# A change to a kernel

A Trainium2 kernel in Tile for eight cores. Each change is traced through the code before it is run; then its result is given, and at the end why.

## The inputs

From the reference program:

~~~python
D_MODEL = 1024
BATCH = 1
SEQ = 256
DEPTH = 2
MLSTM_HEADS = 4
MLSTM_QK_DIM = 64
MLSTM_V_DIM = 128
MLSTM_CONV = 4
MLSTM_CHUNK = 64
DSA_HEADS = 8
DSA_HEAD_DIM = 64
DSA_LATENT = 128
IDX_HEADS = 8
IDX_DIM = 32
IDX_TOPK_MAX = 256
QUERY_BLOCK = 128
REL_BUCKETS = 32
REL_MAX_DIST = 128
D_FF = 2816
N_EXPERTS = 8
TOP_K = 2
D_FF_EXPERT = 3584
MOE_BLOCK = 256
N_DENSE = (DEPTH + 1) // 2
N_MOE = DEPTH // 2
DN_ALPHA = (2 * DEPTH) ** 0.25
DN_BETA = (8 * DEPTH) ** -0.25
LN_EPS = 1e-5
A_QK = 2 * MLSTM_HEADS * MLSTM_QK_DIM
A_V = MLSTM_HEADS * MLSTM_V_DIM
A_GATE = 2 * MLSTM_HEADS
B_Q = DSA_HEADS * DSA_HEAD_DIM
I_Q = IDX_HEADS * IDX_DIM
PROJ_SIZES = (A_QK, A_V, A_V, A_GATE, B_Q, DSA_LATENT, I_Q, IDX_DIM, IDX_HEADS, D_MODEL, D_MODEL)
D_IN_PROJ = sum(PROJ_SIZES)
kernel_name = 'hybrid_mlstm_dsa_moe_deepnorm'
_drawn_inputs = setup_float32
def setup_float32(seed: int = 0) -> dict:
    key = jax.random.key(0)
    ks = jax.random.split(key, 24)
    nrm = lambda k, shape, sc: jax.random.normal(k, shape, jnp.float32) * sc
    D = D_MODEL
    gate_bias = jnp.stack([nrm(ks[3], (DEPTH, MLSTM_HEADS), 0.1),
                           3.0 + nrm(ks[4], (DEPTH, MLSTM_HEADS), 0.5)], axis=1)
    return {
        'x': nrm(ks[0], (BATCH, SEQ, D), 1.0),
        'w_in': nrm(ks[1], (DEPTH, D, D_IN_PROJ), D ** -0.5),
        'mlstm_conv_w': nrm(ks[2], (DEPTH, MLSTM_CONV, A_QK), MLSTM_CONV ** -0.5),
        'mlstm_gate_bias': gate_bias,
        'mlstm_norm_g': 1.0 + nrm(ks[5], (DEPTH, A_V), 0.02),
        'dsa_kv_norm_g': 1.0 + nrm(ks[6], (DEPTH, DSA_LATENT), 0.02),
        'dsa_w_uk': nrm(ks[7], (DEPTH, DSA_HEADS, DSA_HEAD_DIM, DSA_LATENT), DSA_HEAD_DIM ** -0.5),
        'dsa_w_uv': nrm(ks[8], (DEPTH, DSA_HEADS, DSA_LATENT, DSA_HEAD_DIM), DSA_LATENT ** -0.5),
        'rel_bias': nrm(ks[9], (REL_BUCKETS, DSA_HEADS), 0.5),
        'w_branch_a': nrm(ks[10], (DEPTH, A_V, D), A_V ** -0.5 * DN_BETA),
        'w_branch_b': nrm(ks[11], (DEPTH, B_Q, D), B_Q ** -0.5 * DN_BETA),
        'w_out': nrm(ks[12], (DEPTH, D, D), D ** -0.5 * DN_BETA),
        'ln_g': 1.0 + nrm(ks[13], (DEPTH, 2, D), 0.02),
        'ln_b': nrm(ks[14], (DEPTH, 2, D), 0.02),
        'dense_w_gate': nrm(ks[15], (N_DENSE, D, D_FF), D ** -0.5),
        'dense_w_up': nrm(ks[16], (N_DENSE, D, D_FF), D ** -0.5),
        'dense_w_down': nrm(ks[17], (N_DENSE, D_FF, D), D_FF ** -0.5 * DN_BETA),
        'router_w': nrm(ks[18], (N_MOE, D, N_EXPERTS), D ** -0.5),
        'expert_w_gate': nrm(ks[19], (N_MOE, N_EXPERTS, D, D_FF_EXPERT), D ** -0.5),
        'expert_w_up': nrm(ks[20], (N_MOE, N_EXPERTS, D, D_FF_EXPERT), D ** -0.5),
        'expert_w_down': nrm(ks[21], (N_MOE, N_EXPERTS, D_FF_EXPERT, D), D_FF_EXPERT ** -0.5 * DN_BETA),
    }
def setup_float32(seed=0):
    import zlib
    import numpy as np
    out = dict(_drawn_inputs(seed))
    spreads = {}
    factors = {'mlstm_norm_g': 8.0, 'dsa_kv_norm_g': 8.0, 'rel_bias': 2.688}
    for name, (base, spread) in spreads.items():
        noise = np.random.default_rng([zlib.crc32(name.encode()), seed]).standard_normal(out[name].shape)
        drawn = base * np.exp(spread * noise) if base else spread * noise
        out[name] = __import__('jax').numpy.asarray(drawn.astype(out[name].dtype))
    for name, factor in factors.items():
        out[name] = (out[name] * factor).astype(out[name].dtype)
    return out
def setup_inputs():
    return {k: jnp.asarray(v).astype(jnp.bfloat16) for k, v in setup_float32(0).items()}
~~~

## The kernel

This version passes the check below. Parts that the changes do not touch are left out, as marked.

~~~python
import math
import numpy as np
import ml_dtypes
from concourse import mybir
import concourse.bass as bass
from concourse.kernels.custom_comms.mesh import tile_mesh_einops_device, tile_mesh_allgather_device, tile_mesh_reducescatter_device, tile_mesh_alltoall_device
F32 = mybir.dt.float32
F32R = mybir.dt.float32r
BF = mybir.dt.bfloat16
U32 = mybir.dt.uint32
ACT = mybir.ActivationFunctionType
ALU = mybir.AluOpType
AX = mybir.AxisListType
C8 = ("core_a", "core_b", "hbm")
G = [list(range(8))]
ALPHA = (2 * 2) ** 0.25
EPS = 1e-5
NEG = -1e30
O_QK, O_V, O_O, O_IF, O_BQ, O_BC, O_GA, O_GB = 0, 512, 1024, 1536, 1544, 2056, 2480, 3504
N_CH = 14
CAP = 112
def input_shard_spec():
# ... lines 23 to 51 left out
def kernel(tc, ins, outs):
# ... lines 53 to 67 left out
    e32 = np.tile(np.eye(32, dtype=np.float32), (4, 1))
# ... lines 69 to 75 left out
    iota = np.tile(np.arange(256, dtype=np.float32), (128, 1))
    e32t = np.zeros((128, 128), np.float32)
    e32t[0:32] = e32.T
    iota8 = np.tile(np.arange(8, dtype=np.float32), (128, 1))
# ... lines 80 to 91 left out
    with st:
# ... lines 93 to 95 left out
        wk = st.enter_context(tc.sbuf_pool(name="wk", bufs=1))
        ring = st.enter_context(tc.sbuf_pool(name="ring", bufs=1))
        pp = st.enter_context(tc.psum_pool(name="pp", bufs=8))
        dp = st.enter_context(tc.tile_pool(name="dp", bufs=1, space=bass.MemoryType.DRAM))
        PE = mybir.EngineType.PE
        def PS(name="ps", dt=F32, tag="ps"):
            return pp.tile([128, 512 if dt == F32 else 1024], dt, name=tag, tag=tag, bufs={"ps": 6, "pt": 2}[tag])
        def W(shape, dt, name, bufs=1):
            return wk.tile(shape, dt, name=name, tag=name, bufs=bufs)
        def gate_on(d_, after):
            if after is not None:
                tc.add_manual_dep(d_.ins, after.ins.name, mybir.DependencyInfo(mybir.DependencyClass.Sync, mybir.DependencyReason.DATA), reason="prefetch pacing")
            return d_
        def order(i_, d_):
            tc.add_manual_dep(i_.ins, d_.ins.name, mybir.DependencyInfo(mybir.DependencyClass.NoSync, mybir.DependencyReason.DATA), reason="order")
            return i_
        wz = cp.tile([128, 512], BF, name="wz")
        nc.vector.memset(wz[:], 0.0)
        def warm(k, tag="pt"):
            ps = PS(tag=tag)
            for _ in range(k):
                nc.tensor.matmul(ps[:], lhsT=wz[:, 0:128], rhs=wz[:], start=True, stop=True)
        def load_layer(l, w, part, after=None, first=None, part2=None):
            def dma(**kw):
                return gate_on(nc.sync.dma_start(**kw), after)
            win = ins["w_in"][l].rearrange("(k p) c -> p k c", p=128)
            def ld(nm, shape, src):
                t = lw.tile(shape, BF, name=nm, tag=nm, bufs=1)
                dma(out=t[:], in_=src)
                w[nm] = t
                return t
            if part == 0:
                if part2 != "rest":
                    ld("wk", [128, 8, 40], win[:, :, O_BC + 384:O_BC + 424])
                if part2 == "wk":
                    return
                ld("wi", [128, 8, 256], win[:, :, O_BC + 128:O_BC + 384])
                if first is not None:
                    first()
            elif part == 1:
                tv = lw.tile([128, 8, 258], BF, name="wt", tag="wt")
                w["wt"] = tv
                wif = lw.tile([128, 8, 8], BF, name="wif", tag="wif")
                dma(out=wif[:], in_=win[:, :, O_IF:O_IF + 8])
                dma(out=tv[:, :, 0:128], in_=win[:, :, bass.ds(head * 128 + O_V, 128)])
                dma(out=tv[:, :, 128:256], in_=win[:, :, O_BC:O_BC + 128])
                nc.gpsimd.tensor_copy(tv[:, :, 256:257], wif[:, :, bass.ds(head, 1)])
                nc.gpsimd.tensor_copy(tv[:, :, 257:258], wif[:, :, bass.ds(head + 4, 1)])
            else:
                if part2 != "rest":
                    tq = lw.tile([128, 8, 128], BF, name="wqk", tag="wqk")
                    w["wqk"] = tq
                    dma(out=tq[:, :, 0:64], in_=win[:, :, bass.ds(head * 64, 64)])
                    dma(out=tq[:, :, 64:128], in_=win[:, :, bass.ds(head * 64 + 256, 64)])
                if part2 == "qk":
                    return
                ld("wbq", [128, 8, 64], win[:, :, bass.ds(pid * 64 + O_BQ, 64)])
                ld("wuk", [64, 128], ins["dsa_w_uk"][l, 0])
                ld("wo", [128, 8, 128], win[:, :, bass.ds(head * 128 + O_O, 128)])
                ld("wga", [128, 8, 128], win[:, :, bass.ds(pid * 128 + O_GA, 128)])
                ld("wgb", [128, 8, 128], win[:, :, bass.ds(pid * 128 + O_GB, 128)])
                ld("wuv", [128, 64], ins["dsa_w_uv"][l, 0])
                ld("wba", [128, 4, 128], ins["w_branch_a"][l].rearrange("(h p) c -> p h c", p=128))
                t = lw.tile([128, 8, 128], BF, name="wbb", tag="wbb", bufs=1)
                dma(out=t[0:64], in_=ins["w_branch_b"][l].rearrange("(h p) c -> p h c", p=64))
                w["wbb"] = t
# ... lines 162 to 164 left out
        tabw = cp.tile([1, 1], F32, name="tabw")
# ... lines 166 to 168 left out
        cbs = cp.tile([128, 512], BF, name="cbs")
        nc.sync.dma_start(out=cbs[:], in_=t_cb[:, :])
        def make_ik4(w, behind=None):
            ik4 = lw.tile([128, 8, 4, 32], BF, name="ik4", tag="ik4")
            for j in range(4):
                i_ = (nc.gpsimd if j % 2 or behind is not None else nc.vector).tensor_copy(ik4[:, :, j, :], w["wk"][:, :, 0:32])
                if behind is not None:
                    order(i_, behind)
            w["ik4"] = ik4
        L = {}
        load_layer(0, L, 0, part2="wk")
        make_ik4(L)
        xn = wk.tile([128, 2, 1024], BF, name="xn", tag="evac0")
        for b in range(2):
            nc.sync.dma_start(out=xn[:, b], in_=ins["x"][0, b * 128:(b + 1) * 128])
        cas = cp.tile([128, 176], F32, name="cas")
        nc.scalar.dma_start(out=cas[:], in_=t_ca[:, :])
        E32 = cas[:, 0:32]
        HM = cas[:, 32:48].rearrange("p (g h) -> p g h", g=2)
        E32T = cas[0:32, 48:176]
        identb = cbs[:, 0:128]
        BMASK = cbs[:, 128:384].rearrange("p (g h q) -> p g h q", g=2, h=4)
        flipb = cbs[:, 384:512]
        ic = cp.tile([32, 256], BF, name="ic")
        mc = cp.tile([128, 256], BF, name="mc")
        cfs = cp.tile([128, 512], F32, name="cfs")
        cms = cp.tile([128, 392], F32, name="cms")
        identf = cfs[:, 0:128]
        ONES = cfs[:, 128:256]
        UPPER = cfs[:, 256:384]
        AVG = cfs[:, 384:512]
        SUP = cms[:, 0:128]
        IOTA = cms[:, 128:384]
        IOTA8 = cms[0:32, 384:392]
        vec = W([76, 128], BF, "vec")
        gb = cp.tile([128, 4], BF, name="gb")
        kg = cp.tile([128, 2, 128], BF, name="kg")
# ... lines 206 to 208 left out
        def load_wout(l, t=None, qs=range(4), after=None):
            if t is None:
                t = ring.tile([128, 8, 1024], BF, name="wout", tag="wout")
            src = ins["w_out"][l].rearrange("(k p) d -> p k d", p=128)
            for q in qs:
                gate_on(nc.sync.dma_start(out=t[:, 2 * q:2 * q + 2, :], in_=src[:, 2 * q:2 * q + 2, :]), after)
            return t
        def first_():
            nc.sync.dma_start(out=cfs[:], in_=t_cf[:, :])
            nc.sync.dma_start(out=mc[:], in_=t_mc[bass.ds(half, 1)].rearrange("o s t -> (o s) t"))
            nc.sync.dma_start(out=kg[:].rearrange("p l c -> p (l c)"), in_=ins["dsa_kv_norm_g"].rearrange("(o l) c -> o (l c)", o=1).broadcast_to([128, 256]))
# ... lines 220 to 233 left out
        XTs = [xp.tile([128, 256, 8], BF, name=f"xT{i}") for i in range(2)]
# ... lines 235 to 248 left out
        gbf = cp.tile([128, 4], F32, name="gbf")
        nc.gpsimd.tensor_copy(gbf[:], gb[:])
        epst = cp.tile([128, 4], F32, name="epst")
        nc.gpsimd.memset(epst[:, 0:2], EPS)
        nc.gpsimd.memset(epst[:, 2:4], -0.5)
        mhalf = cp.tile([128, 32], F32, name="mhalf")
        nc.gpsimd.memset(mhalf[:], -0.5)
        onesb = cp.tile([1, 128], F32, name="ones1")
        nc.gpsimd.memset(onesb[:], 1.0)
        avgn = cp.tile([128, 2], F32, name="avgn")
        nc.gpsimd.memset(avgn[:, 0:1], -1.0 / 1024.0)
        nc.gpsimd.memset(avgn[:, 1:2], 1.0 / 1024.0)
        epsc = cp.tile([1, 1], F32, name="epsc")
        nc.gpsimd.memset(epsc[:], EPS / (ALPHA * ALPHA))
        onesB = cp.tile([128, 128], BF, name="onesB")
        nc.gpsimd.memset(onesB[:], 1.0)
        supB = cp.tile([128, 128], BF, name="supB")
        vecT = cp.tile([128, 76], F32, name="vecT")
        LNG = vecT[:, 0:32].rearrange("p (l a k) -> p l a k", l=2, a=2)
        LNB = vecT[:, 32:64].rearrange("p (l a k) -> p l a k", l=2, a=2)
        hank = cp.tile([128, 2, 256], BF, name="hank")
        dgcs = {}
        bvds = []
        def tables():
# ... lines 273 to 281 left out
            bvd = dp.tile([512], BF, name="bvd")
            nc.scalar.dma_start(out=bvd[:], in_=bvr[:])
            bvds.append(bvd)
        def hankel():
            bvd = bvds[0]
            for b in range(2):
                base = bvd[128 - 128 * b:]
                src = bass.AP(tensor=base.tensor, offset=base.offset, ap=[[1, 128], [1, 256]])
                nc.sync.dma_start(out=hank[:, b, :], in_=src)
        def make_dgc(l, after):
            dgc = lw.tile([128, 4, 128], F32R, name="dgc", tag="dgc")
            for j in range(4):
                c = 64 + l * 4 + j
                gate_on(nc.gpsimd.tensor_scalar(dgc[:, j, :], identf, vecT[:, c:c + 1], None, ALU.mult), after)
            return dgc
        wout = ring.tile([128, 8, 1024], BF, name="wout", tag="wout")
        dgu = ring.tile([128, 2, 8, 352], BF, name="dgu", tag="s0")
        dd = ring.tile([128, 3, 1024], BF, name="dd", tag="s1")
        rw = cp.tile([128, 8, 8], BF, name="rw")
        def load_gu(a_, nm_, after):
                gate_on(nc.sync.dma_start(out=dgu[:, a_], in_=ins[nm_][0].rearrange("(k p) f -> p k f", p=128)), after)
        def load_down(after):
            for d_ in (
                nc.sync.dma_start(out=dd[:, 0:2, :], in_=ins["dense_w_down"][0, 0:256, :].rearrange("(f p) d -> p f d", p=128)),
                nc.sync.dma_start(out=dd[0:96, 2, :], in_=ins["dense_w_down"][0, 256:352, :]),
            ):
                gate_on(d_, after)
        def rpow(out, in_):
            n = out.shape[1]
            nc.gpsimd.tensor_tensor(out, in_, epst[:, 0:n], ALU.add)
            nc.gpsimd.tensor_tensor(out, out, epst[:, 2:2 + n], ALU.pow)
        def rhs_all(x, kt):
            return x[:, :, kt]
        def lhs_blk(x, kt, b):
            return x[:, b * 128:(b + 1) * 128, kt]
# ... lines 317 to 319 left out
        SLOTS = ["s2", "s3", "s4", "s5", "s0", "s1", ((lw, "wi", 2048), (lw, "wt", 2064), (wk, "evac1", 2048)), "wout"]
        chunks = []
        def load_small(after):
            gate_on(nc.sync.dma_start(out=rw[:], in_=ins["router_w"][0].rearrange("(k p) e -> p k e", p=128)), after)
            gate_on(nc.sync.dma_start(out=cms[:], in_=t_cm[:, :]), after)
            nc.gpsimd.tensor_copy(supB[:], SUP)
        n_piece = [0]
        def load_pieces(k, after=None):
            for _ in range(k):
                c, q = divmod(n_piece[0], 3)
                if c >= N_CH:
                    return
                n_piece[0] += 1
                if q == 0:
                    chunks.append([])
                tag = SLOTS[c % len(SLOTS)]
                if isinstance(tag, str):
                    if q == 0:
                        big = ring.tile([128, 3, 2048], BF, name="chunk", tag=tag)
                        chunks[c] = [big[:, i, :] for i in range(3)]
                    t = chunks[c][q]
                else:
                    pool, nm, pad = tag[q]
                    t = pool.tile([128, pad], BF, name="piece", tag=nm)[:, 0:2048]
                    chunks[c].append(t)
                if q < 2:
                    d_ = nc.sync.dma_start(out=t.rearrange("p (k f) -> p k f", k=8), in_=(e_g, e_u)[q][:, :, c * 256:(c + 1) * 256])
                else:
                    d_ = nc.sync.dma_start(out=t.rearrange("p (f d) -> p f d", f=2), in_=e_d[:, c])
                gate_on(d_, after)
        def mixer(l, w, X, hp, wout, mid=lambda a: None):
            with tc.manual_schedule(engines={mybir.EngineType.Activation}):
                return mixer_(l, w, X, hp, wout, mid)
        def mixer_(l, w, X, hp, wout, mid):
# ... lines 354 to 358 left out
            RX = F32 if hp else BF
# ... lines 360 to 376 left out
                        nc.tensor.matmul(psw[0:32, 0:8], lhsT=own[:, s, :, kt], rhs=w["wk"][:, kt, 32:40], start=(i == 0), stop=(i == n - 1))
# ... lines 378 to 417 left out
            def rx(nm, tag=None):
                if not hp:
                    return w[nm]
                t = wk.tile(list(w[nm].shape), F32, name=nm + "r", tag=tag or nm + "r")
                nc.gpsimd.tensor_copy(t[:], w[nm][:])
                return t
# ... lines 424 to 430 left out
            def token(b):
                for kt in range(8):
                    nc.tensor.matmul(ptk[b][:, 0:258], lhsT=lhs_blk(xh, kt, b), rhs=w["wt"][:, kt, :], start=(kt == 0), stop=(kt == 7))
# ... lines 434 to 453 left out
            ckv = wk.tile([128, 2, 128], RX, name="ckv", tag="ckv")
            ck0 = wk.tile([128, 2, 128], RX, name="ck0", tag="ck0")
# ... lines 456 to 463 left out
            bq = wk.tile([64, 256], RX, name="bq", tag="bq")
# ... lines 465 to 489 left out
            ql = wk.tile([128, 256], RX, name="ql", tag="ql")
# ... lines 491 to 493 left out
            ckT = wk.tile([128, 256], RX, name="ckT", tag="ckT")
# ... lines 495 to 504 left out
            va = wk.tile([128, 2, 129], RX, name="va", tag="va")
# ... lines 506 to 531 left out
            qT = wk.tile([64, 128], RX, name="qT", tag="qT")
            kT = wk.tile([64, 256], RX, name="kT", tag="kT")
# ... lines 534 to 543 left out
            P = W([128, 2, 256], F32, "P")
            mx = W([128, 2], F32, "mx")
            sm = W([128, 2], F32, "sm")
            PT = wk.tile([128, 3, 128], RX, name="PT", tag="rl")
            Pn = P if hp else wk.tile([128, 2, 256], BF, name="Pn", tag="th")
# ... lines 549 to 561 left out
            nc.tensor.matmul(psM[:, 0:256], lhsT=onesB[:], rhs=dM[:].unsqueeze(1).broadcast_to([128, 2, 128]), start=True, stop=False)
            nc.tensor.matmul(psM[:, 0:256], lhsT=identb, rhs=mc[:], start=False, stop=True)
            wT = W([128, 2, 128], F32, "wT")
            for kb in range(2):
# ... lines 566 to 573 left out
            def gate_mm(a, kts=range(8)):
                if psg[a] is None:
                    psg[a] = PS(tag="pt")
                for kt in kts:
                    nc.tensor.matmul(psg[a][:, 0:256], lhsT=w[("wga", "wgb")[a]][:, kt, :], rhs=rhs_all(xh, kt), start=(kt == 0), stop=(kt == 7))
            def gate(a):
                nc.scalar.activation(tg[:, a, :], psg[a][:, 0:256], ACT.Tanh, scale=0.5)
            for b in range(2):
                with hi_():
                    psT = PS("ps", RX)
                    for kb in range(b + 1):
                        nc.tensor.transpose(psT[:, kb * 128:(kb + 1) * 128], Pn[:, b, kb * 128:(kb + 1) * 128], identx)
                    nc.scalar.activation(PT[:, b:2 * b + 1, :], psT[:, 0:(b + 1) * 128].rearrange("p (a t) -> p a t", t=128), ACT.Copy)
                if not hp:
                    gate_mm(0, (range(0, 4), range(4, 6))[b])
            sw = wk.tile([128, 2, 128], RX, name="sw", tag="sw")
# ... lines 590 to 598 left out
            nc.scalar.activation(to[:], pso[:, bass.ds(half * 128, 128)], ACT.Tanh, scale=0.5)
            nc.gpsimd.tensor_scalar(to[:], to[:], 1.0, vecT[:, 72 + l:73 + l], ALU.add, ALU.mult)
            with hi_():
                psO = PS()
# ... lines 603 to 605 left out
                ol = wk.tile([128, 256], RX, name="ol", tag="ol")
                nc.scalar.activation(ol[:], psO[:, 0:256], ACT.Copy)
            ns = W([128, 4], F32, "ns")
            bs = W([128, 6], F32, "bs")
# ... lines 610 to 613 left out
            nc.vector.bn_aggr(mv[:], bs[:])
            nc.vector.scalar_tensor_tensor(ns[:, 1:2], ns[:, 0:1], EPS, mv[:, 1:2], ALU.mult, ALU.add)
            nc.gpsimd.tensor_tensor(ns[:, 2:3], ns[:, 1:2], mhalf[:, 0:1], ALU.pow)
            hn = wk.tile([128, 128], F32, name="hn", tag="da")
            nc.vector.tensor_scalar(hn[:], psn[:, 0:128], mv[:, 0:1], ns[:, 2:3], ALU.subtract, ALU.mult)
            with hi_():
                psy = PS()
                nc.tensor.matmul(psy[0:nb, 0:256], lhsT=wuv[:], rhs=ol[:], start=True, stop=True)
                ybs = wk.tile([nb, 256], BF, name="ybs", tag="ybs")
                nc.scalar.activation(ybs[:], psy[0:nb, 0:256], ACT.Copy)
                if hp:
                    nc.vector.tensor_tensor(ybs[64:128, :], psy[64:128, 0:256], ybs[64:128, :], ALU.subtract)
                ybA = wk.tile([nb, 8, 256], BF, name="ybA", tag="ybA")
                tile_mesh_allgather_device(tc, ybA[:], ybs[:], "R p t -> S p R t", replica_groups=G)
            if hp:
                gate_mm(0)
# ... lines 630 to 638 left out
            yas = wk.tile([128, nS, 128], BF, name="yas", tag="yas")
            if hp:
                ya = W([128, 128], F32, "ya")
                nc.vector.tensor_tensor(ya[:], psh[:, 0:128], to[:], ALU.mult)
                nc.scalar.activation(yas[:, 0, :], ya[:], ACT.Copy)
                nc.vector.tensor_tensor(yas[:, 1, :], ya[:], yas[:, 0, :], ALU.subtract)
            else:
                nc.vector.tensor_tensor(yas[:, 0, :], psh[:, 0:128], to[:], ALU.mult)
            yaA = wk.tile([128, 8, nS, 128], BF, name="yaA", tag="yaA")
            tile_mesh_allgather_device(tc, yaA[:], yas[:], "R p s t -> S p R s t", replica_groups=G, stream="ya")
            gate(1)
            if hp:
# ... lines 651 to 654 left out
            for h in range(8):
                f_ = nc.tensor.matmul(psBb[:, 0:256], lhsT=w["wbb"][0:nb, h, :], rhs=ybA[:, h, :], start=(h == 0), stop=(h == 7))
                if h == 0:
                    mid("merge", f_)
            nc.vector.scalar_tensor_tensor(mb[:], tg[:, 1, :], 1.0, psBb[:, 0:256], ALU.add, ALU.mult)
            psA = PS()
            for h in range(4):
                for s in range(nS):
                    f_ = nc.tensor.matmul(psA[:, 0:256], lhsT=w["wba"][:, h, :], rhs=yaA[:, 2 * h:2 * h + 2, s, :], start=(h == 0 and s == 0), stop=(h == 3 and s == nS - 1))
                    if h == 0 and s == 0:
                        mid("merge2", f_)
            nc.vector.scalar_tensor_tensor(ma[:], tg[:, 0, :], 1.0, psA[:, 0:256], ALU.add, ALU.mult)
            mg = wk.tile([128, 8, nS, 32], BF, name="mg", tag="mg")
            mav, mbv = (t[:].rearrange("p (r t) -> p r t", r=8) for t in (ma, mb))
            if hp:
                nc.vector.tensor_tensor(ma[:], ma[:], mb[:], ALU.add)
                nc.scalar.activation(mg[:, :, 0, :], mav, ACT.Copy)
                mid("mg", nc.vector.tensor_tensor(mg[:, :, 1, :], mav, mg[:, :, 0, :], ALU.subtract))
            else:
                nc.vector.tensor_tensor(mg[:, :, 0, :], mav, mbv, ALU.add)
            mgO = wk.tile([128, 8, nS, 32], BF, name="mgO", tag="mgO")
            tile_mesh_alltoall_device(tc, mgO[:].rearrange("p r s t -> p r (s t)"), mg[:].rearrange("p r s t -> p r (s t)"), replica_groups=G)
            warm(6)
            m = nS * 32
            z_ = []
            for h in range(2):
                psZ = PS()
                for c in range(4):
                    cb = 4 * h + c
                    for kt in range(8):
                        f_ = nc.tensor.matmul(psZ[:, c * m:(c + 1) * m], lhsT=(wout[0] if l else wout)[:, kt, cb * 128:(cb + 1) * 128], rhs=mgO[:, kt, :, :], start=(kt == 0), stop=(kt == 7))
                        if cb == 0 and kt == 0:
                            mid("wout", f_)
                v = psZ[:, 0:4 * m].rearrange("p (c s t) -> p s t c", c=4, t=32)
                z_.append([v[:, k] for k in range(nS)])
            return z_, own
        def cols(h):
            return lambda t: t[:, :, 4 * h:4 * h + 4]
        pow_ = []
        def layer_norm(parts, xr, coef, l, a, nm, final=False, post=None, stat=None):
            z = W([128, 32, 8], F32, "z")
            st_ = W([128, 2, 32], F32, "st")
            zj = W([128, 32, 8], F32, "zj")
            psa = PS()
            psm = PS()
            nc.tensor.matmul(psa[0:32, 2:3], lhsT=onesb[0:1, 0:32], rhs=epsc[:], start=True, stop=False)
            for h in range(2):
                piece = cols(h)
                cur = xr
                for p_ in parts[h]:
                    f_ = nc.vector.scalar_tensor_tensor(piece(z), p_, coef / ALPHA, piece(cur), ALU.mult, ALU.add)
                    cur = z
                nc.scalar.activation(piece(zj), piece(z), ACT.Square)
                nc.vector.tensor_reduce(st_[:, h, :], piece(z), axis=AX.X, op=ALU.add)
                for c in range(4 * h, 4 * h + 4):
                    nc.tensor.matmul(psa[0:32, 0:2], lhsT=z[:, :, c], rhs=avgn[:], start=False, stop=False)
                for c in range(4 * h, 4 * h + 4):
                    nc.tensor.matmul(psa[0:32, 2:3], lhsT=zj[:, :, c], rhs=avgn[:, 1:2], start=False, stop=(c == 7))
                if h:
                    if stat is not None:
                        stat(f_)
                    for k in range(2):
                        nc.tensor.matmul(psm[:, 0:32], lhsT=AVG, rhs=st_[:, k, :], start=(k == 0), stop=(k == 1))
            warm(2 if final else 3)
            sa = W([32, 4], F32, "sa")
            with tc.high_priority():
                nc.vector.tensor_copy(sa[:, 0:3], psa[0:32, 0:3])
                sa_ = nc.vector.scalar_tensor_tensor(sa[:, 3:4], sa[:, 1:2], sa[:, 0:1], sa[:, 2:3], ALU.mult, ALU.add)
                pow_.append(nc.gpsimd.tensor_tensor(sa[:, 3:4], sa[:, 3:4], mhalf[0:32, 0:1], ALU.pow))
                dg = W([32, 32], F32, "dg")
                nc.vector.tensor_scalar(dg[:], identf[0:32, 0:32], sa[:, 3:4], None, ALU.mult)
            psd = PS()
            nc.tensor.matmul(psd[:, 0:32], lhsT=ONES[0:32, :], rhs=dg[:], start=True, stop=True)
            if post is not None:
                post()
            def bt(t, n=8):
                return t.unsqueeze(2).broadcast_to([128, 32, n])
            def bk(t):
                return t.unsqueeze(1).broadcast_to([128, 32, t.shape[1]])
            order(nc.vector.tensor_tensor(z[:], z[:], bt(psm[:, 0:32]), ALU.subtract), sa_)
            nc.vector.tensor_tensor(z[:], z[:], bk(LNG[:, l, a, :]), ALU.mult)
            if final:
                o = []
                for h in range(2):
                    hs = slice(4 * h, 4 * h + 4)
                    t = W([128, 32, 4], BF, "of%d" % h)
                    z_ = nc.vector.tensor_tensor(z[:, :, hs], z[:, :, hs], bt(psd[:, 0:32], 4), ALU.mult)
                    if h:
                        order(z_, t_)
                    t_ = nc.vector.tensor_tensor(t[:], z[:, :, hs], bk(LNB[:, l, a, hs]), ALU.add)
                    o.append(t)
                return o
            nc.vector.tensor_tensor(z[:], z[:], bt(psd[:, 0:32]), ALU.mult)
            xo = xp.tile([128, 32, 8], F32, name=nm, tag={"x1": "xa", "x2": "xb", "x3": "xa"}[nm])
            nc.vector.tensor_tensor(xo[:], z[:], bk(LNB[:, l, a, :]), ALU.add)
            return xo
        def gather_x(xo, dst):
            xs = W([128, 2, 256], BF, "xs")
            xf = xo[:].rearrange("p t k -> p (t k)")
            nc.scalar.activation(xs[:, 0], xf, ACT.Copy)
            nc.vector.tensor_tensor(xs[:, 1], xf, xs[:, 0], ALU.subtract)
            for s in range(2):
                tile_mesh_allgather_device(tc, dst[s][:].rearrange("p (R t) k -> p R (t k)", R=8), xs[:, s], "R p f -> S p R f", replica_groups=G, stream="x%d" % s)
            return dst
        glu_n = [0]
        def glu_tmp():
            k = glu_n[0] % 2
            glu_n[0] += 1
            tags = (("ma", "ql", "z"), ("mb", "ckT", "zj"))[k]
            return [wk.tile([128, 256], F32, name=nm, tag=t) for nm, t in zip(("th2", "s1", "hf"), tags)]
        def glu(psg, psu, hT, np_, N, lo):
            th, s1, h = glu_tmp()
            nc.scalar.activation(th[0:np_, 0:N], psg, ACT.Tanh, scale=0.5)
            nc.vector.scalar_tensor_tensor(s1[0:np_, 0:N], th[0:np_, 0:N], 1.0, psg, ALU.add, ALU.mult)
            nc.vector.scalar_tensor_tensor(h[0:np_, 0:N], s1[0:np_, 0:N], 0.5, psu, ALU.mult, ALU.mult)
            nc.scalar.activation(hT, h[0:np_, 0:N], ACT.Copy)
            nc.vector.tensor_tensor(lo, h[0:np_, 0:N], hT, ALU.subtract)
        L1 = {}
        wout1 = []
        def mid0(where, f_):
            if where == "sel":
                gate_on(nc.sync.dma_start(out=L["wbb"][64:128], in_=ins["w_branch_b"][0].rearrange("(h p) c -> p h c", p=64)), f_)
                load_wout(0, wout, range(3), f_)
            elif where == "merge2":
                load_wout(0, wout, range(3, 4), f_)
            elif where == "mg":
                load_gu(0, "dense_w_gate", f_)
            elif where == "wout":
                load_gu(1, "dense_w_up", f_)
                load_layer(1, L1, 0, f_)
        def mid1(where, f_):
            if where == "own":
                load_wout(1, wout1[0], range(1, 4), f_)
                load_small(f_)
                load_pieces(5, f_)
            elif where == "sel":
                load_pieces(3, f_)
            elif where == "merge":
                load_pieces(1, f_)
            elif where == "wout":
                load_pieces(5, f_)
        def early1(f_):
            wout1[0] = load_wout(1, qs=range(1), after=f_)
# ... lines 798 to 801 left out
        hTs = wk.tile([128, 2, 3, 256], BF, name="hTs", tag="yaA")
        fs = [128, 128, 96]
        for f in range(3):
# ... lines 805 to 807 left out
            for (pt, wt) in ((psg, 0), (psu, 1)):
                for s in range(2):
                    for kt in range(8):
                        i = s * 8 + kt
                        f_ = nc.tensor.matmul(pt[0:n, 0:256], lhsT=dgu[:, wt, kt, f * 128:f * 128 + n], rhs=rhs_all(X1[s], kt), start=(i == 0), stop=(i == 15))
                        if not wout1:
                            load_down(f_)
                            load_layer(1, L1, 1, f_)
                            load_layer(1, L1, 2, f_)
                            load_pieces(2, f_)
                            wout1.append(None)
            glu(psg[0:n, 0:256], psu[0:n, 0:256], hTs[0:n, 0, f, :], n, 256, hTs[0:n, 1, f, :])
        red = [W([128, 32, 4], F32, "redf%d" % h) for h in range(2)]
        with tc.manual_schedule(engines={mybir.EngineType.Pool}):
            for hf in range(2):
                ev = wk.tile([128, 8, 32, 4], F32, name="ev", tag="evac%d" % hf)
                psW = [PS(), PS()]
                def dense_down(c2, ff):
                    for c in range(2):
                        cb = hf * 4 + c2 * 2 + c
                        for f in ff:
                            for s in range(2):
                                nc.tensor.matmul(psW[c2][:, c * 256:(c + 1) * 256], lhsT=dd[0:fs[f], f, cb * 128:(cb + 1) * 128], rhs=hTs[0:fs[f], s, f, :], start=(c == 0 and f == 0 and s == 0), stop=(c == 1 and f == 2 and s == 1))
                if hf == 0:
                    for c2 in range(2):
                        dense_down(c2, (0, 1))
                for c2 in range(2):
                    dense_down(c2, (2,) if hf == 0 else (0, 1, 2))
                    dst = ev[:, :, :, c2 * 2:(c2 + 1) * 2].rearrange("p S t c -> p (S t) c")
                    src = psW[c2][:].rearrange("p (c m) -> p m c", c=2)
                    if c2 == 0:
                        nc.scalar.activation(dst, src, ACT.Copy)
                    else:
                        nc.vector.tensor_copy(dst, src)
                rv = wk.tile([128, 8, 128], F32, name="rv", tag=("ybA","rv1")[hf])
                tile_mesh_alltoall_device(tc, rv[:], ev[:].rearrange("p S t c -> p S (t c)"), replica_groups=G, stream="rs%d" % hf)
                nc.vector.tensor_reduce(red[hf][:].rearrange("p t c -> p (t c)"), rv[:].rearrange("p R n -> p n R"), axis=AX.X, op=ALU.add)
        warm(18)
        x2 = layer_norm([[red[h][:]] for h in range(2)], x1, 1.0, 0, 1, "x2", post=lambda: warm(12), stat=early1)
        X2 = gather_x(x2, XTs)
        pm, _ = mixer(1, L1, X2, False, wout1, mid1)
        x3 = layer_norm(pm, x2, 0.5, 1, 0, "x3", post=lambda: warm(4))
        x3b = W([128, 32, 8], BF, "x3b")
        nc.scalar.activation(x3b[:], x3[:], ACT.Copy)
        psR = PS()
        for kt in range(8):
            nc.tensor.matmul(psR[0:32, 0:8], lhsT=x3b[:, :, kt], rhs=rw[:, kt, :], start=(kt == 0), stop=(kt == 7))
        xN = wk.tile([128, 2, 1024], BF, name="xN", tag="ybA")
        with tc.high_priority():
# ... lines 857 to 872 left out
            nc.vector.tensor_tensor(g2[:], o1[:], o2[:], ALU.subtract)
            nc.vector.tensor_tensor(o1[:], o1[:], o2[:], ALU.add)
            ga = W([32, 8], F32, "ga")
            nc.vector.scalar_tensor_tensor(ga[:], g2[:], dl[:, 1:2], o1[:], ALU.mult, ALU.add)
        gA = W([128, 2, 8], F32, "gA")
        tile_mesh_allgather_device(
            tc, gA[:].rearrange("p j e -> p (j e)"), ga[:], "R (i j) e -> S (R i) (j e)",
            sizes={"i": 16, "j": 2}, replica_groups=G, stream="x1")
        pst = PS("ps", BF)
        for kt in range(8):
            nc.tensor.transpose(pst[0:32, kt * 128:(kt + 1) * 128], x3b[:, :, kt], identb)
        x3n = W([32, 1024], BF, "nat")
        for h in range(2):
            nc.scalar.activation(x3n[:, h * 512:(h + 1) * 512], pst[0:32, h * 512:(h + 1) * 512], ACT.Copy)
        tile_mesh_allgather_device(
            tc, xN[:].rearrange("p j d -> p (j d)"), x3n[:], "R (i j) d -> S (R i) (j d)",
            sizes={"i": 16, "j": 2}, replica_groups=G, stream="x0")
        warm(9)
        msk = W([128, 2], F32, "msk")
        mskb = W([128, 2], BF, "mskb")
        gate = W([128, 2], F32, "gate")
        with tc.high_priority():
            f_ = nc.vector.tensor_scalar(mskb[:], gA[:, :, bass.ds(pid, 1)].rearrange("p j o -> p (j o)"), 0.0, None, ALU.is_gt)
            nc.vector.tensor_copy(msk[:], mskb[:])
        load_pieces(24 - n_piece[0], f_)
        nc.gpsimd.tensor_copy(gate[:], gA[:, :, bass.ds(pid, 1)].rearrange("p j o -> p (j o)"))
        psp = PS()
# ... lines 900 to 909 left out
        cnt = W([1, 1], mybir.dt.int32, "cnt")
        nc.vector.tensor_tensor(cnt[:], pos[0:1, 2:3], pos[0:1, 3:4], ALU.add)
        cntv = nc.values_load(cnt[0:1, 0:1], min_val=0, max_val=256)
        def gather_tokens(s0, n, nm):
            xg = wk.tile([128, 8, n], BF, name="xg" + nm, tag="xg" + nm)
            per = 512 // n if n <= 128 else 2
            for k0 in range(0, 8, per):
                kn = min(per, 8 - k0)
                psx = PS()
                for k in range(kn):
                    for j in range(2):
                        nc.tensor.matmul(psx[:, k * n:(k + 1) * n], lhsT=xN[:, j, (k0 + k) * 128:(k0 + k + 1) * 128], rhs=Pm[:, j, s0:s0 + n], start=(j == 0), stop=(j == 1))
                nc.vector.tensor_copy(xg[:, k0:k0 + kn, :], psx[:, 0:kn * n].rearrange("p (k n) -> p k n", n=n))
            return xg
        hTa = [wk.tile([128, 2, 128], BF, name="hTa%d" % i, tag="hTa%d" % i) for i in range(2)]
        for t_ in hTa:
            nc.gpsimd.memset(t_[:, :, CAP:128], 0.0)
        def gate_up(ch, xg, n, hT):
            fn = 2 if 4 * n <= 512 else 1
            for f0 in range(0, 2, fn):
                psg = PS()
# ... lines 931 to 938 left out
                nc.scalar.activation(th[:, 0:m], psg[:, 0:m], ACT.Tanh, scale=0.5)
                nc.vector.scalar_tensor_tensor(s1[:, 0:m], th[:, 0:m], 1.0, psg[:, 0:m], ALU.add, ALU.mult)
                nc.vector.scalar_tensor_tensor(hv, s1[:, 0:m].rearrange("p (f n) -> p f n", n=n), 0.5, psg[:, m:2 * m].rearrange("p (f n) -> p f n", n=n), ALU.mult, ALU.mult)
        def down(ch, hT, psY, first, last, ms):
            for fi in range(2):
                for mi, (m0, mn) in enumerate(ms):
                    for cc in range(2):
                        nc.tensor.matmul(psY[mi][cc][0:mn, :], lhsT=hT[:, fi, m0:m0 + mn], rhs=ch[2][:, fi * 1024 + cc * 512:fi * 1024 + (cc + 1) * 512], start=(first and fi == 0), stop=(last and fi == 1))
# ... lines 947 to 950 left out
        def slots(s0, n):
# ... lines 952 to 956 left out
            gs = W([128, 1], F32, "gs")
            nc.vector.tensor_tensor(gs[0:n, :], g_[0:n, 0:1], g_[0:n, 1:2], ALU.add)
            psp2 = PS("ps", BF)
            for j in range(2):
                nc.tensor.transpose(psp2[0:n, j * 128:(j + 1) * 128], Pm[:, j, s0:s0 + n], identb)
            PmT = W([128, 256], BF, "PmT")
            nc.scalar.activation(PmT[0:n, :], psp2[0:n, 0:256], ACT.Copy)
            return gs, PmT
        gs, PmT = slots(0, CAP)
        psY = [[PS(tag="pt"), PS(tag="pt")]]
        for c in range(N_CH + 1):
            if c < N_CH:
                load_pieces(3 * (c + 1) - n_piece[0])
                gate_up(chunks[c], xg, CAP, hTa[c % 2])
            if c:
                down(chunks[c - 1], hTa[(c - 1) % 2], psY, c == 1, c == N_CH, [(0, 128)])
        ysb = [wk.tile([128, 512], BF, name="ysb%d" % c, tag=("yaA", "P")[c]) for c in range(2)]
        for h in range(2):
            hs = slice(256 * h, 256 * h + 256)
            nc.scalar.activation(ysb[0][0:CAP, hs], psY[0][0][0:CAP, hs], ACT.Copy, scale=gs[0:CAP, :])
            nc.vector.tensor_scalar(ysb[1][0:CAP, hs], psY[0][1][0:CAP, hs], gs[0:CAP, :], None, ALU.mult)
        evs = [wk.tile([128, 8, 16, 2, 4], BF, name="ev%d" % h, tag="evac%d" % h) for h in range(2)]
        def scatter(ysb, PmT, n, add):
            for c2 in range(4):
                psZ = PS()
                for c in range(2):
                    cb = c2 * 2 + c
                    nc.tensor.matmul(psZ[:, c * 256:(c + 1) * 256], lhsT=ysb[cb // 4][0:n, (cb % 4) * 128:(cb % 4 + 1) * 128], rhs=PmT[0:n, :], start=True, stop=True)
                for c in range(2):
                    dst = evs[c2 // 2][:, :, :, :, c2 % 2 * 2 + c].rearrange("p R i j -> p R j i")
                    src = psZ[:, c * 256:(c + 1) * 256].rearrange("p (j R i) -> p R j i", j=2, R=8)
                    if add:
                        nc.vector.tensor_tensor(dst, src, dst, ALU.add)
                    elif c == 0:
                        nc.scalar.activation(dst, src, ACT.Copy)
                    else:
                        nc.vector.tensor_copy(dst, src)
        scatter(ysb, PmT, CAP, False)
        sched.close()
        with tc.If(cntv > CAP):
# ... lines 997 to 1000 left out
            def zero(first):
                for mi, (m0, mn) in enumerate(ms):
                    for cc in range(2):
                        nc.tensor.matmul(psY2[mi][cc][0:mn, :], lhsT=wz[:, 0:mn], rhs=wz[:, 0:512], start=first, stop=not first)
            zero(True)
            with tc.For_i(0, N_CH, 1) as c:
                t = ring.tile([128, 3, 2048], BF, name="chunk", tag="s2")
# ... lines 1008 to 1012 left out
                gate_up(t, xg2, n2, hT)
                down(t, hT, psY2, False, False, ms)
            zero(False)
            for mi, (m0, mn) in enumerate(ms):
                gs2, PmT2 = slots(CAP + m0, mn)
                for c in range(2):
                    nc.vector.tensor_scalar(ysb[c][0:mn, :], psY2[mi][c][0:mn, :], gs2[0:mn, :], None, ALU.mult)
                scatter(ysb, PmT2, mn, True)
        red = []
        rvb = wk.tile([128, 2, 8, 128], BF, name="rvb", tag="rv1")
        sched2 = contextlib.ExitStack()
        sched2.enter_context(tc.manual_schedule(engines={PE}))
        warm(11)
        for h in range(2):
            rv = rvb[:, h]
            tile_mesh_alltoall_device(tc, rv, evs[h][:].rearrange("p S i j c -> p S (i j c)"), replica_groups=G, stream="rs%d" % h)
            psr = PS()
            for r in range(8):
                nc.tensor.matmul(psr[:, 0:128], lhsT=identb, rhs=rv[:, r, :], start=(r == 0), stop=(r == 7))
            red.append(psr[:, 0:128].rearrange("p (t c) -> p t c", c=4))
        of = layer_norm([[red[h]] for h in range(2)], x3, 1.0, 1, 1, "xo", final=True)
        for h in range(2):
            pst = PS("ps", BF)
            for kt in range(4):
                nc.tensor.transpose(pst[0:32, kt * 128:(kt + 1) * 128], of[h][:, :, kt], identb)
            on = wk.tile([32, 512], BF, name="on%d" % h, tag=("nat", "uq")[h])
            if h == 0:
                nc.scalar.activation(on[:], pst[0:32, 0:512], ACT.Copy)
            else:
                nc.vector.tensor_copy(on[:], pst[0:32, 0:512])
            oA = lw.tile([128, 2, 512], BF, name="oA%d" % h, tag=("wqk", "wo")[h])
            tile_mesh_allgather_device(
                tc, oA[:].rearrange("p j d -> p (j d)"), on[:], "R (i j) d -> S (R i) (j d)",
                sizes={"i": 16, "j": 2}, replica_groups=G, stream="x%d" % h)
            nc.sync.dma_start(out=outs[0][0].rearrange("(p j) d -> p j d", j=2)[:, :, h * 512:(h + 1) * 512], in_=oA[:])
        sched2.close()
~~~

## The check

Each version is built for the chip and then run in the instruction-level simulator with its race detector on. The run must end, and the outputs must be finite and agree with the reference within bounds. A version can fail by a data race, a semaphore race, a deadlock, NaN or inf, wrong values, a read of memory that it has not written, or a refusal by the build. The simulator fills memory that was never written with NaN and refuses most reads of bytes that still belong to an earlier tile. Tile gives a tile its slot at its first write; tiles of one tag take their slots in the order in which the code first writes them, while other ready work may be reordered; a deadlock over slots is found when the kernel is built.

## Change 1, to the kernel above

~~~diff
--- before.py
+++ after.py
@@ -814,13 +814,14 @@
                             load_down(f_)
                             load_layer(1, L1, 1, f_)
                             load_layer(1, L1, 2, f_)
-                            load_pieces(2, f_)
+                            load_pieces(1, f_)
                             wout1.append(None)
             glu(psg[0:n, 0:256], psu[0:n, 0:256], hTs[0:n, 0, f, :], n, 256, hTs[0:n, 1, f, :])
         red = [W([128, 32, 4], F32, "redf%d" % h) for h in range(2)]
         with tc.manual_schedule(engines={mybir.EngineType.Pool}):
             for hf in range(2):
-                ev = wk.tile([128, 8, 32, 4], F32, name="ev", tag="evac%d" % hf)
+                ev = wk.tile([128, 2, 8, 32, 2], F32, name="ev", tag="evac%d" % hf)
+                rv = wk.tile([128, 2, 8, 64], F32, name="rv", tag=("ybA", "rv1")[hf])
                 psW = [PS(), PS()]
                 def dense_down(c2, ff):
                     for c in range(2):
@@ -833,15 +834,14 @@
                         dense_down(c2, (0, 1))
                 for c2 in range(2):
                     dense_down(c2, (2,) if hf == 0 else (0, 1, 2))
-                    dst = ev[:, :, :, c2 * 2:(c2 + 1) * 2].rearrange("p S t c -> p (S t) c")
-                    src = psW[c2][:].rearrange("p (c m) -> p m c", c=2)
-                    if c2 == 0:
-                        nc.scalar.activation(dst, src, ACT.Copy)
-                    else:
-                        nc.vector.tensor_copy(dst, src)
-                rv = wk.tile([128, 8, 128], F32, name="rv", tag=("ybA","rv1")[hf])
-                tile_mesh_alltoall_device(tc, rv[:], ev[:].rearrange("p S t c -> p S (t c)"), replica_groups=G, stream="rs%d" % hf)
-                nc.vector.tensor_reduce(red[hf][:].rearrange("p t c -> p (t c)"), rv[:].rearrange("p R n -> p n R"), axis=AX.X, op=ALU.add)
+                    for c in range(2):
+                        dst = ev[:, c2].rearrange("p S t c -> p (S t) c")[:, :, c]
+                        if c == 0:
+                            nc.scalar.activation(dst, psW[c2][:, 0:256], ACT.Copy)
+                        else:
+                            nc.vector.tensor_copy(dst, psW[c2][:, 256:512])
+                    tile_mesh_alltoall_device(tc, rv[:, c2], ev[:, c2].rearrange("p S t c -> p S (t c)"), replica_groups=G, stream="rs%d" % (2 * hf + c2))
+                    nc.vector.tensor_reduce(red[hf][:, :, 2 * c2:2 * c2 + 2], rv[:, c2].rearrange("p R (t c) -> p t c R", c=2), axis=AX.X, op=ALU.add)
         warm(18)
         x2 = layer_norm([[red[h][:]] for h in range(2)], x1, 1.0, 0, 1, "x2", post=lambda: warm(12), stat=early1)
         X2 = gather_x(x2, XTs)
@@ -975,7 +975,7 @@
             hs = slice(256 * h, 256 * h + 256)
             nc.scalar.activation(ysb[0][0:CAP, hs], psY[0][0][0:CAP, hs], ACT.Copy, scale=gs[0:CAP, :])
             nc.vector.tensor_scalar(ysb[1][0:CAP, hs], psY[0][1][0:CAP, hs], gs[0:CAP, :], None, ALU.mult)
-        evs = [wk.tile([128, 8, 16, 2, 4], BF, name="ev%d" % h, tag="evac%d" % h) for h in range(2)]
+        evs = [wk.tile([128, 2, 8, 16, 2, 2], BF, name="ev%d" % h, tag="evac%d" % h) for h in range(2)]
         def scatter(ysb, PmT, n, add):
             for c2 in range(4):
                 psZ = PS()
@@ -983,7 +983,7 @@
                     cb = c2 * 2 + c
                     nc.tensor.matmul(psZ[:, c * 256:(c + 1) * 256], lhsT=ysb[cb // 4][0:n, (cb % 4) * 128:(cb % 4 + 1) * 128], rhs=PmT[0:n, :], start=True, stop=True)
                 for c in range(2):
-                    dst = evs[c2 // 2][:, :, :, :, c2 % 2 * 2 + c].rearrange("p R i j -> p R j i")
+                    dst = evs[c2 // 2][:, c2 % 2, :, :, :, c].rearrange("p R i j -> p R j i")
                     src = psZ[:, c * 256:(c + 1) * 256].rearrange("p (j R i) -> p R j i", j=2, R=8)
                     if add:
                         nc.vector.tensor_tensor(dst, src, dst, ALU.add)
@@ -1019,17 +1019,18 @@
                     nc.vector.tensor_scalar(ysb[c][0:mn, :], psY2[mi][c][0:mn, :], gs2[0:mn, :], None, ALU.mult)
                 scatter(ysb, PmT2, mn, True)
         red = []
-        rvb = wk.tile([128, 2, 8, 128], BF, name="rvb", tag="rv1")
+        rvb = wk.tile([128, 4, 8, 64], BF, name="rvb", tag="rv1")
         sched2 = contextlib.ExitStack()
         sched2.enter_context(tc.manual_schedule(engines={PE}))
         warm(11)
         for h in range(2):
-            rv = rvb[:, h]
-            tile_mesh_alltoall_device(tc, rv, evs[h][:].rearrange("p S i j c -> p S (i j c)"), replica_groups=G, stream="rs%d" % h)
             psr = PS()
-            for r in range(8):
-                nc.tensor.matmul(psr[:, 0:128], lhsT=identb, rhs=rv[:, r, :], start=(r == 0), stop=(r == 7))
-            red.append(psr[:, 0:128].rearrange("p (t c) -> p t c", c=4))
+            for q in range(2):
+                rv = rvb[:, 2 * h + q]
+                tile_mesh_alltoall_device(tc, rv, evs[h][:, q].rearrange("p S i j c -> p S (i j c)"), replica_groups=G, stream="rs%d" % (2 * h + q))
+                for r in range(8):
+                    nc.tensor.matmul(psr[:, q * 64:(q + 1) * 64], lhsT=identb, rhs=rv[:, r, :], start=(r == 0), stop=(r == 7))
+            red.append(psr[:, 0:128].rearrange("p (q t c) -> p t q c", q=2, c=2))
         of = layer_norm([[red[h]] for h in range(2)], x3, 1.0, 1, 1, "xo", final=True)
         for h in range(2):
             pst = PS("ps", BF)
~~~

### Trace

1. The diff, hunk by hunk.
   - Dense loop: `load_pieces(2, f_)` becomes `load_pieces(1, f_)`; this touches chunk tag s2 and the `n_piece` count.
   - `ev` becomes [128,2,8,32,2] F32 (tags evac0/evac1). `rv` becomes [128,2,8,64] F32 (tags ybA/rv1), and its `tile()` call moves up.
   - Evacuation of `psW[c2]` becomes one ScalarE copy and one VectorE copy per bank. There is one all-to-all and one reduce per `c2`, on streams rs0 to rs3.
   - `evs` becomes [128,2,8,16,2,2] BF; the scatter's `dst` index changes.
   - `rvb` becomes [128,4,8,64] BF on tag rv1. There are two all-to-alls per `h`, two accumulation groups per `psr` bank, and `red` is viewed as "p t q c".

2. Prefetch count. Does the tenth-odd piece still arrive before its reader?
   - Before: 2, then 5, 3, 1 and 5, giving 16. The call `load_pieces(24 - n_piece[0], f_)` adds 8.
   - Now: 1, 6, 9, 10, 15, then 9 more, again 24.
   - The first trip loads c=0, q=0 and creates the s2 chunk. In "own", pieces 1 to 5 finish chunk 0 and load chunk 1. The "wout" call ends at piece 14, the last of chunk 4. The later call loads chunks 5, 6 and 7.
   - At c=0 of the expert loop `load_pieces(3 - 24)` runs no trip, as before; at c=8 it loads 3.
   - Chunk 5 uses s1, the slot of `dd`, whose last matmuls precede it. Chunk 6's third piece uses evac1 after `ev` of hf=1 and before `evs[1]`, so that order of first writes is unchanged. Every piece is still loaded before its `gate_up`.

3. Space. `ev` is 2·8·32·2 = 1024 elements against 8·32·4 = 1024. `rv` is 2·8·64 = 1024 against 8·128 = 1024. `evs` is 2·8·16·2·2 = 1024 against 8·16·2·4 = 1024, and `rvb` is 4·8·64 = 2048 against 2·8·128 = 2048. Dtypes are unchanged, so no tag grows.

4. Does the earlier `rv` call take its slot too soon?
   - A slot is taken at first write, which is the all-to-all with c2=0, after both copies into `ev[:, 0]`.
   - For hf=0 tag ybA last held the mixer's `ybA`, whose readers are the `psBb` matmuls of layer 0. The next taker of that tag is layer 1's `ybA`, written after the reduces.
   - rv1 goes to hf=1 and later to `rvb`. No tile holds a slot that its own producer needs.

5. Dense evacuation values.
   - `dense_down` writes column c·256+m with m = S·32+t. The new `dst` for c2=1, c=0 is `ev[:, 1]` flattened to 256 positions of step 2; S has step 64 and t has step 2, and 32·2 = 64, so the merge is exact.
   - Its source `psW[1][:, 0:256]` has 256 columns. The second copy takes 256:512 into c=1. Together they fill all 1024 elements before hf ends, and each all-to-all reads only its own half, filled by both copies.

6. Bank conflict: the two copies read one bank from ScalarE and VectorE.
   - The Trainium skill's PSUM page says that read against read in one bank and quadrant collides.
   - Here both reads are of one Tile tensor, and Tile's bank tracker serialises two engines on the same bank. The matmuls that wrote it are likewise ordered ahead. This costs time but leaves no unordered pair.

7. Dense exchange and reduce.
   - `rv[:, c2]` is [128,8,64] and the sent view is [128,8,64].
   - The reduce input "p R (t c) -> p t c R" is [128,32,2,8] with steps 2, 1, 64; reducing X leaves [128,32,2], the shape of `red[hf][:, :, 2*c2:2*c2+2]`. For hf=1, c2=1 these are columns 2 and 3 of the second half, which is cb 6 and 7. `dense_down` used cb = 4+2+c, so they agree.
   - All four column ranges of `red` are written before `layer_norm` reads them.

8. Streams. Does sharing a name mix two exchanges?
   - Dense uses rs0, rs1, rs2, rs3, once each, and the expert part uses the same four once each much later. Each consecutive exchange within a phase has its own name.
   - Every core runs the same unrolled order, with Pool's order fixed in the dense block. The helper's body is not printed; the Trainium skill does not say how it assigns semaphores, so no fault can be read here.

9. Scatter.
   - `evs[c2 // 2][:, c2 % 2, :, :, :, c]` is p R i j; rearranged to p R j i its steps are 64, 2, 4. The source is (j R i) viewed as p R j i, [128,8,2,16], which matches.
   - c2=0..3 with c=0,1 cover all eight column blocks. The overflow `add` reads the same `dst` that the first scatter wrote.

10. Two groups in one `psr` bank. Does the second `start` spoil the first group?
    - q=0 runs r=0..7 into columns 0:64, then q=1 opens with start=True at 64:128. By the PSUM page a start clears bits over the whole 2 KiB bank but not data.
    - Group q=0 has already had r=7, and PE is in `manual_schedule`, so program order keeps the groups apart. Matmuls r=1..7 of q=1 add on columns whose bits q=1's r=0 set. VectorE reads `psr` only after both groups.

11. The view given to `layer_norm`.
    - `red[h]` is [128,32,2,2] with steps 2, 64, 1, used as `p_` beside `piece(z)` and `piece(cur)`, both [128,32,4].
    - Order of the stream: t, q, c against t and column 4h+2q+c; the counts are 128 and 128, so each element meets its partner.
    - The pattern has three free dimensions. The Vector page gives three 3-D patterns for a two-tensor layout, and the SBUF page counts partitions apart, so it is encodable.
    - One input is in PSUM, the others are in SBUF. What remains is a rank difference: whether the builder insists on equal shapes rather than equal counts is not shown by the printed code, whose elementwise calls all have equal shapes. This stays a risk, not a finding.

12. Forecast. No unordered access, lost bytes or slot cycle follows from the lines. The riskiest new access is the PSUM read through "p t q c": its values are closed by the index match of step 11 and by the PE order of step 10, while its rank of 4 beside 3 could still bring a build refusal. The expectation is a pass, with that refusal as the main alternative.

Verdict before the run: it passes the check (chance of passing: 64 in 100).

### Result

The version was refused by the build.

~~~text
AssertionError: scalar_tensor_tensor: in0 lowers to [[512, 128], [2, 32], [64, 2], [1, 2]], which has 3 free dimensions of more than one element; the compiler back end takes at most two besides the partition dimension (contiguous dimensions merge: slice or rearrange the operand so that they do, or issue one scalar_tensor_tensor per outer index) (the compiler back end: "ScalarTensorTensor instruction requires 2D or 3D inputs")
~~~

## Trying a fix

The message rejects in0 of a scalar_tensor_tensor: 128 partitions of step 512, then [2, 32], [64, 2], [1, 2]. Those are t, q and c of `psr[:, 0:128].rearrange("p (q t c) -> p t q c", q=2, c=2)`, which `layer_norm` takes as `p_`. Going from t to q to c, no neighbouring pair merges: 2·1 is not 64 and 32·2 is not 2. Three free dimensions remain, and two are allowed. Step 11 judged the pattern encodable and feared only unequal ranks. Before the change the view was (t c) with c=4, contiguous. The repair can present each 64-column half separately, against two columns of `z` and `cur`. Splitting the read keeps the four exchanges and the plain matmul outputs. The other printed scalar_tensor_tensor calls have at most two free dimensions.

~~~diff
--- before.py
+++ after.py
@@ -703,5 +703,8 @@
                 cur = xr
                 for p_ in parts[h]:
-                    f_ = nc.vector.scalar_tensor_tensor(piece(z), p_, coef / ALPHA, piece(cur), ALU.mult, ALU.add)
+                    vs = p_ if isinstance(p_, list) else [p_]
+                    n_ = 4 // len(vs)
+                    for q, v_ in enumerate(vs):
+                        f_ = nc.vector.scalar_tensor_tensor(piece(z)[:, :, q * n_:(q + 1) * n_], v_, coef / ALPHA, piece(cur)[:, :, q * n_:(q + 1) * n_], ALU.mult, ALU.add)
                     cur = z
                 nc.scalar.activation(piece(zj), piece(z), ACT.Square)
@@ -1031,5 +1034,5 @@
                 for r in range(8):
                     nc.tensor.matmul(psr[:, q * 64:(q + 1) * 64], lhsT=identb, rhs=rv[:, r, :], start=(r == 0), stop=(r == 7))
-            red.append(psr[:, 0:128].rearrange("p (q t c) -> p t q c", q=2, c=2))
+            red.append([psr[:, q * 64:(q + 1) * 64].rearrange("p (t c) -> p t c", c=2) for q in range(2)])
         of = layer_norm([[red[h]] for h in range(2)], x3, 1.0, 1, 1, "xo", final=True)
         for h in range(2):
~~~

Each half of `psr` is now a contiguous [128,32,2] view, and its partners in `z` and `cur` have steps 8 and 1, so every operand has at most two free dimensions. Two calls of two columns cover the four of each `h`; other callers keep one call of width 4. Both reads follow all matmuls of the bank. The remaining risk is a later fault in the four exchange streams or `rvb`, which the refusal may have hidden. Chance of passing: 80 in 100.

The patched version passed the check.

The pass confirms that the view of three free dimensions was the only refusal, and that the four exchanges and `rvb` work together; the patched version was not run on a chip. The patch cures the fault for the check. It adds one VectorE call per `h` in the final `layer_norm` and keeps the change whole. Copying `psr` to SBUF in (t, c) order is another place, untried. "32·2 is not 2" is the wrong test for t with q: the t step of 2 would have to be 2·64 = 128. The sentence on the other calls rests, for `hv`, on left-out lines.

## Why change 1 failed

The deciding rule comes from the build's message: this instruction takes at most two free dimensions besides the partition, counted after contiguous ones merge. Before the change each `psr` bank held one group already in (t, c) order with c=4, so its view merged into a single run of 128 and kept within the limit.

On a chip. The build refuses this version, so no program exists and nothing reaches a chip.

The trace in hindsight. Step 11 went wrong after finding the right operand and steps. It wrote: "The Vector page gives three 3-D patterns for a two-tensor layout, and the SBUF page counts partitions apart, so it is encodable." The three 3-D patterns belong to `s3s3d3_tt`, which the Trainium skill's page on DVE scalar operands says has no immediates, whereas this call carries the scalar `coef / ALPHA`. The step also assumed, untested, that a 3-D pattern leaves three dimensions beside the partition. The message counts the partition as one of the three.

What the step left as a risk was unequal ranks, which is not what the build objected to. The patched version passed once each half was read with at most two free dimensions.

Step 2's totals recount correctly: 1, 5, 3, 1 and 5 give 15, and the later call adds 9 to reach 24.

To carry over. When a change splits a buffer into blocks and re-interleaves them in a view, write out the view's [step, count] pairs, drop the counts of one, merge what merges, and count what is left for each instruction that reads it; `scalar_tensor_tensor` takes at most two free dimensions besides the partition.
